# A change to a kernel

A Trainium2 kernel in Tile. Each change is traced through the code before it is run; then its result is given, and at the end why.

## The inputs

From the reference program:

~~~python
D_MODEL = 1024
BATCH = 1
SEQ = 512
DEPTH = 2
GRID_W = 64
CTX_LEN = 256
N_MIXERS = 4
MIX_CONV = 0
MIX_POOL = 1
MIX_MLA = 2
MIX_CHUNK = 3
BRANCH = D_MODEL
EPS = 1e-6
CONV_WIDTH = 31
POOL_WINDOWS = (2, 4, 8, 16)
POOL_GROUP = BRANCH // len(POOL_WINDOWS)
MLA_HEADS = D_MODEL // 128
MLA_NOPE = 128
MLA_ROPE = 64
MLA_V = 128
MLA_Q_RANK = 3 * D_MODEL // 8
MLA_KV_RANK = D_MODEL // 4
MLA_KVC = MLA_KV_RANK + MLA_ROPE
MLA_SCALE = (MLA_NOPE + MLA_ROPE) ** -0.5
ROPE_THETA = 10000.0
Q_BLOCK = 128
CHUNK = 128
CHUNK_GROUPS = 8
CHUNK_GC = BRANCH // CHUNK_GROUPS
DEPTH_2 = 1
SB_HEADS = 16
SB_HEAD_DIM = 64
SB_WIDTH = SB_HEADS * SB_HEAD_DIM
RET_HEADS = 4
RET_QK_DIM = 256
RET_V_DIM = 2 * RET_QK_DIM
RET_QK_WIDTH = RET_HEADS * RET_QK_DIM
RET_V_WIDTH = RET_HEADS * RET_V_DIM
N_BRANCH = 2
BLOCK = 128
D_FF = -(-8 * D_MODEL // (3 * 256)) * 256
ROPE_BASE = 10000.0
N_MOD = 6
IN_WIDTH = 3 * SB_WIDTH + 2 * RET_QK_WIDTH + 2 * RET_V_WIDTH + N_BRANCH * D_MODEL
def setup_inputs(seed=0):
    out = dict(first_inputs(seed))
    for name, value in second_inputs(seed + 1).items():
        if name != "x":
            out[name + "_2"] = value
    return out
def setup_inputs(seed=0):
    import zlib
    import numpy as np
    out = dict(_drawn_inputs(seed))
    spreads = {}
    factors = {'norm_g': 3.2,
     'b_mod': 5.792,
     'cv_db': 8.0,
     'cv_ln_g': 7.122,
     'cv_ln_b': 8.0,
     'pl_scale': 5.311,
     'g_norm1_2': 13.561,
     'b_branch_2': 62.926,
     'g_norm2_2': 13.07,
     'g_final_2': 8.145}
    for name, (base, spread) in spreads.items():
        noise = np.random.default_rng([zlib.crc32(name.encode()), seed]).standard_normal(out[name].shape)
        drawn = base * np.exp(spread * noise) if base else spread * noise
        out[name] = jnp.asarray(drawn.astype(out[name].dtype))
    for name, factor in factors.items():
        out[name] = (out[name] * factor).astype(out[name].dtype)
    return out
~~~

## The kernel

This version passes the check below.

~~~python
from contextlib import ExitStack
import numpy as np
import concourse.bass as bass
from concourse import mybir
from concourse._compat import with_exitstack
F32 = mybir.dt.float32
F32R = mybir.dt.float32r
AF = mybir.ActivationFunctionType
ALU = mybir.AluOpType
P = 128
T = 512
D = 1024
KC = D // P
DFF = 2816
NF = DFF // P
TAPS = 31
HALO = TAPS // 2
EPS = 1e-6
WINDOWS = (2, 4, 8, 16)
RET_HEADS = 4
BIG = -float(2.0 ** 100)
WIDE = T + 2 * 16
GB = 8
VEC = {}
_n = 0
for _name, _w in (
    ("norm_g0", 8), ("norm_g1", 8), ("b_mod0", 24), ("b_mod1", 24), ("dw", 8 * TAPS), ("db", 8), ("dwe", 256), ("dbe", 8),
    ("ln_g", 8), ("ln_b", 8), ("pl_scale", 8), ("b_ada", 48), ("g1", 8), ("g2", 8), ("gf", 8),
    ("b_br", 16),
):
    VEC[_name] = _n
    _n += _w
NVEC = _n
def of(name, pairs):
    return [(name, k, m) for k, m in pairs]
def blocks_m_major(ms, ks):
    return [(k, m) for m in ms for k in ks]
def blocks_k_major(ms, ks):
    return [(k, m) for k in ks for m in ms]
K8 = range(KC)
CV_FIRST = [0, 8, 1, 9, 2, 10]
CV_REST = [m for i in range(3, 8) for m in (i, 8 + i)] + list(range(16, 24))
TAIL = blocks_k_major(range(6), K8) + blocks_m_major((6, 7), K8)
GRP = [(k, 2 * g + m) for g in range(4) for m in range(2) for k in (2 * g, 2 * g + 1)]
SBQ, SBK, SBV, RQ, RK, RV, RG, BRS, BRR = 0, 8, 16, 24, 32, 40, 56, 72, 80
def wide(base, n=4):
    return [(k, base + i) for k in K8 for i in range(n)]
SB_ORDER = "q0 k0 q1 k1 v0 q2 k2 q3 k3 v1 q4 k4 q5 k5 v2 q6 k6 q7 k7 v3".split()
def in2(name, i):
    if name == "v":
        return wide(SBV + 2 * i, 2)
    if name in "qk":
        return blocks_m_major(((SBQ if name == "q" else SBK) + i,), K8)
    if name == "rqk":
        return blocks_m_major((RQ + 2 * i, RQ + 2 * i + 1, RK + 2 * i, RK + 2 * i + 1), K8)
    if name == "rv":
        return wide(RV + 4 * i)
    if name == "rg":
        return blocks_m_major(range(RG + 4 * i, RG + 4 * i + 4), K8)
    return blocks_m_major(range(BRS, BRS + 16), K8)
BLOCKS = of("cv_w_in", blocks_k_major(CV_FIRST, K8) + blocks_m_major(CV_REST, K8)) + of("cv_w_out", TAIL)
BLOCKS += of("pl_w_in", blocks_m_major(range(16), K8)) + of("pl_w_grp", GRP) + of("pl_w_out", TAIL)
for _w in SB_ORDER:
    BLOCKS += of("w_in_2", in2(_w[0], int(_w[1:])))
for _h in range(RET_HEADS):
    if _h == 0:
        BLOCKS += of("w_in_2", in2("rqk", 0) + in2("rg", 0) + in2("rv", 0))
        BLOCKS += of("w_proj_sb_2", blocks_m_major(K8, K8))
    else:
        BLOCKS += of("w_in_2", in2("rv", _h) + in2("rg", _h))
    BLOCKS += of("w_in_2", in2("rqk", _h + 1) if _h + 1 < RET_HEADS else in2("br", 0))
    BLOCKS += of("w_proj_ret_2", blocks_m_major(K8, range(4 * _h, 4 * _h + 4)))
BLOCKS += of("w_out_2", TAIL)
for _i in range(NF):
    BLOCKS += of("w_ffn_in_2", blocks_m_major((_i, NF + _i), K8))
BLOCKS += of("w_ffn_out_2", blocks_m_major(range(8), range(NF)))
LEAD = 2
@with_exitstack
def body(ctx: ExitStack, tc, ap, out):
    nc = tc.nc
    PS = bass.MemoryType.PSUM
    const = ctx.enter_context(tc.tile_pool(name="const", bufs=1))
    wst = ctx.enter_context(tc.tile_pool(name="wst", bufs=4))
    wsp = ctx.enter_context(tc.tile_pool(name="wsp", bufs=3))
    hp = ctx.enter_context(tc.tile_pool(name="hp", bufs=16))
    tiny = ctx.enter_context(tc.tile_pool(name="tiny", bufs=4))
    psm = ctx.enter_context(tc.tile_pool(name="psm", bufs=2, space=PS))
    psr = ctx.enter_context(tc.tile_pool(name="psr", bufs=2, space=PS))
    uid = [0]
    def nm(p):
        uid[0] += 1
        return f"{p}{uid[0]}"
    class Phase:
        def __init__(self, name, bufs):
            self.stack, self.name = ExitStack(), name
            self.pool = {}
            for t, n in bufs.items():
                kw = {"space": PS} if t in "zd" else {}
                self.pool[t] = self.stack.enter_context(tc.tile_pool(name=f"{name}_{t}", bufs=n, reuse_waits="tile", **kw))
        def close(self):
            self.stack.close()
    phase = [Phase("A", {"y": 5, "e": 9, "p": 3, "dg": 4, "v": 2, "c": 9, "a": 22, "g": 2, "z": 2, "d": 2})]
    def at(tag="a", dt=F32, n=T):
        return phase[0].pool[tag].tile([P, n], dt, tag=tag, name=nm(tag))
    def ht():
        return hp.tile([P, T], F32R, tag="h", name=nm("h"))
    def pm():
        return psm.tile([P, T], F32, tag="m", name=nm("m"))
    def pz():
        return at("z")
    def pr():
        return psr.tile([P, T], F32, tag="r", name=nm("r"))
    def f(x):
        return x.bitcast(F32)
    mm = nc.tensor.matmul
    V, A, G = nc.vector, nc.scalar, nc.gpsimd
    HALF = (slice(0, 64), slice(64, 128))
    vec = const.tile([P, NVEC], F32, name="vec")
    ident = const.tile([P, P], F32, name="ident")
    x = []
    with tc.high_priority(offset=10000):
        for k in range(KC):
            t = const.tile([P, T], F32, name=nm("x"))
            nc.sync.dma_start(out=t, in_=ap["xt"][k])
            x.append(t)
        nc.sync.dma_start(out=ident, in_=ap["cst"][:, 0:P])
        nc.sync.dma_start(out=vec, in_=ap["vec"])
    def vc(name, i, n=1):
        return vec[:, VEC[name] + i:VEC[name] + i + n]
    def silu_c(name):
        t = const.tile([P, D], F32, tag="cb", name=nm("cb"))
        nc.sync.dma_start(out=t, in_=ap[name].broadcast_to((P, D)))
        A.activation(out=t, in_=t, func=AF.Silu)
        return t
    with tc.high_priority(offset=10000):
        cb = [silu_c("c")]
    cst = at()
    nc.scalar.dma_start(out=cst, in_=ap["cst"])
    cstr = const.tile([P, 4 * P], F32R, name="cstr")
    V.tensor_copy(out=cstr, in_=cst)
    identr, tri, upper, mask = (cstr[:, i * P:(i + 1) * P] for i in range(4))
    ones1 = const.tile([P, 1], F32, name="ones1")
    V.memset(ones1, 1.0)
    avg = const.tile([P, P], F32, name="avg")
    V.memset(avg, 1.0 / P)
    halfn = const.tile([P, 4], F32, name="halfn")
    V.memset(halfn, -0.5)
    mod = const.tile([P, 96], F32, name="mod")
    b1 = const.tile([P, 32], F32, name="b1")
    V.tensor_scalar(out=b1[:, 0:8], in0=vc("b_mod0", 8, 8), scalar1=1.0, scalar2=None, op0=ALU.add)
    V.tensor_scalar(out=b1[:, 8:16], in0=vc("b_mod1", 8, 8), scalar1=1.0, scalar2=None, op0=ALU.add)
    V.tensor_scalar(out=b1[:, 16:24], in0=vc("b_ada", 8, 8), scalar1=1.0, scalar2=None, op0=ALU.add)
    V.tensor_scalar(out=b1[:, 24:32], in0=vc("b_ada", 32, 8), scalar1=1.0, scalar2=None, op0=ALU.add)
    def bias_of(j):
        if j < 24:
            return b1[:, j - 8:j - 7] if 8 <= j < 16 else vc("b_mod0", j)
        if j < 48:
            j -= 24
            return b1[:, j:j + 1] if 8 <= j < 16 else vc("b_mod1", j)
        j -= 48
        if 8 <= j < 16:
            return b1[:, j + 8:j + 9]
        if 32 <= j < 40:
            return b1[:, j - 8:j - 7]
        return vc("b_ada", j)
    done, pace = [0], [0]
    def gemv():
        i = done[0]
        if i >= 96:
            return
        done[0] += 1
        if i == 48:
            cb.append(silu_c("c_2"))
        j = MOD_ORDER[i]
        with tc.high_priority(offset=3000):
            t = at("g", F32, D) if "g" in phase[0].pool else wst.tile([P, D], F32, tag="w", name=nm("gw"))
            nc.sync.dma_start(out=t, in_=ap["wmod"][j])
        V.tensor_tensor_reduce(
            out=t, in0=t, in1=cb[-1], scale=1.0, scalar=bias_of(j),
            op0=ALU.mult, op1=ALU.add, accum_out=mod[:, j:j + 1])
    def need(n):
        while done[0] < n:
            gemv()
    at_block, loaded, groups = [0], [0], {}
    def group(g):
        while loaded[0] <= min(g + LEAD, len(BLOCKS) // GB - 1):
            n = loaded[0]
            loaded[0] += 1
            for _ in range(pace[0]):
                gemv()
            w = wst.tile([P, GB * P], F32, tag="w", name=nm("w"))
            with tc.high_priority(offset=3000):
                nc.sync.dma_start(out=w, in_=ap["weights"][n])
            hi = wsp.tile([P, GB * P], F32R, tag="hi", name=nm("whi"))
            lo = wsp.tile([P, GB * P], F32R, tag="lo", name=nm("wlo"))
            A.copy(out=hi, in_=w)
            V.tensor_sub(out=lo, in0=w, in1=f(hi))
            groups[n] = hi, lo
        return groups[g]
    def block(i, n=1):
        g, r = divmod(at_block[0] + i, GB)
        hi, lo = group(g)
        return hi[:, r * P:(r + n) * P], lo[:, r * P:(r + n) * P]
    def mm3(o, l, r, first, last):
        mm(o, l[0], r[0], start=first, stop=False)
        mm(o, l[0], r[1], start=False, stop=False)
        mm(o, l[1], r[0], start=False, stop=last)
    def cols(hl, a, b):
        return hl[0][:, a:b], hl[1][:, a:b]
    turn = [0]
    def acc():
        turn[0] += 1
        return pm() if turn[0] % 2 else pz()
    def lin(src, ms, kn, evac, halves=False, acc=acc):
        if not halves:
            for m in ms:
                o = acc()
                for k in range(kn):
                    mm3(o, block(0), src[k], k == 0, k == kn - 1)
                    at_block[0] += 1
                evac(m, o, 0, T)
            return
        for a in (0, T // 2):
            b = a + T // 2
            for i, m in enumerate(ms):
                o = acc()
                for k in range(kn):
                    mm3(o[:, a:b], block(i * kn + k), cols(src[k], a, b), k == 0, k == kn - 1)
                evac(m, o, a, b)
        at_block[0] += len(ms) * kn
    def lin_k(src, ms, kn, evac):
        os = [pm() if i < 2 else at("d") if i > 3 and "d" in phase[0].pool else pz() for i in range(len(ms))]
        for k in range(kn):
            s = src(k) if callable(src) else src[k]
            for i in range(len(ms)):
                mm3(os[i], block(0), s, k == 0, k == kn - 1)
                at_block[0] += 1
        for i, m in enumerate(ms):
            evac(m, os[i], 0, T)
    def split(src, scale=None, into=None, tag="a"):
        hi, lo = into or (at(tag, F32R), at(tag, F32R))
        if scale is None:
            A.copy(out=hi, in_=src)
            V.tensor_sub(out=lo, in0=src, in1=f(hi))
        else:
            A.mul(out=hi, in_=src, mul=scale)
            V.scalar_tensor_tensor(out=lo, in0=src, scalar=scale, in1=f(hi), op0=ALU.mult, op1=ALU.subtract)
        return hi, lo
    def split_in(t, a=0, b=T, into=None, eng=None, n=T, tag="a"):
        hi, lo = into or (at(tag, F32R, n), at(tag, F32R, n))
        V.tensor_copy(out=hi[:, a:b], in_=t[:, a:b])
        (eng or V).tensor_tensor(out=lo[:, a:b], in0=t[:, a:b], in1=f(hi[:, a:b]), op=ALU.subtract)
        return hi, lo
    class Stat:
        def __init__(self, eng):
            self.n, self.acc, self.eng = 0, None, eng
        def add(self, t):
            self.n += 1
            if self.n == 1:
                self.acc = t
                return
            n = self.acc
            self.eng.tensor_tensor(out=n, in0=self.acc, in1=t, op=ALU.add)
    def colsum(ps, c0, tiles, a, b):
        for j in range(a // P, b // P):
            for i, t in enumerate(tiles):
                mm(ps[:, c0 + j:c0 + j + 1], t[:, j * P:(j + 1) * P], ones1, start=i == 0, stop=i == len(tiles) - 1)
    def bcast(ps, r, a, b):
        for j in range(a // P, b // P):
            mm(ps[:, j * P:(j + 1) * P], r[:, j:j + 1].to_broadcast([P, P]), ident, start=True, stop=True)
    def rsqrt_mean(sq, n, a, b, rb, meanwhile=None):
        j0, j1 = a // P, b // P
        c = pr()
        colsum(c, 0, sq, a, b)
        v = tiny.tile([P, 4], F32, tag="v", name=nm("v"))
        V.tensor_scalar(out=v[:, j0:j1], in0=c[:, j0:j1], scalar1=1.0 / n, scalar2=EPS, op0=ALU.mult, op1=ALU.add)
        r = tiny.tile([P, 4], F32, tag="r", name=nm("r"))
        G.tensor_tensor(out=r[:, j0:j1], in0=v[:, j0:j1], in1=halfn[:, j0:j1], op=ALU.pow)
        if meanwhile:
            next(meanwhile)
        bcast(rb, r, a, b)
    class Norm:
        def __init__(self, gcol, shcol, tag, eng=G, n=5):
            self.g, self.sh, self.tag = gcol, shcol, tag
            self.sum, self.n = Stat(eng), n
            self.tail = {}
            self.h = {}
        def chunk(self, m, a, b):
            if m < self.n:
                t = at(self.tag)
                A.activation(out=t, in_=x[m], func=AF.Square)
                self.sum.add(t)
                return
            if m not in self.tail:
                self.tail[m] = at(self.tag)
            A.activation(out=self.tail[m][:, a:b], in_=x[m][:, a:b], func=AF.Square)
        def stat(self, a, b):
            self.rb = pr()
            rsqrt_mean([self.sum.acc, *self.tail.values()], D, a, b, self.rb)
        def finish(self, a, b):
            self.stat(a, b)
            for k in range(KC):
                self.make(k, a, b)
        def make(self, k, a, b, pool=False):
            if k not in self.h:
                self.h[k] = (ht(), ht())
            hi, lo = self.h[k]
            t = at(self.tag)[:, a:b]
            V.scalar_tensor_tensor(out=t, in0=x[k][:, a:b], scalar=self.g(k), in1=self.rb[:, a:b], op0=ALU.mult, op1=ALU.mult)
            A.activation(out=hi[:, a:b], in_=t, func=AF.Identity, bias=self.sh(k))
            if pool:
                A.activation(out=t, in_=t, func=AF.Identity, bias=self.sh(k))
                G.tensor_tensor(out=lo[:, a:b], in0=t, in1=f(hi[:, a:b]), op=ALU.subtract)
            else:
                V.scalar_tensor_tensor(out=lo[:, a:b], in0=t, scalar=self.sh(k), in1=f(hi[:, a:b]), op0=ALU.add, op1=ALU.subtract)
    geff = const.tile([P, 32], F32, name="geff")
    def make_geff(i, gname, sccol, k0=0, n=8):
        V.tensor_tensor(out=geff[:, 8 * i + k0:8 * i + k0 + n], in0=vc(gname, k0, n), in1=mod[:, sccol + k0:sccol + k0 + n], op=ALU.mult)
    n0 = Norm(lambda k: geff[:, k:k + 1], lambda k: mod[:, k:k + 1], "c")
    sq = []
    for k in range(KC):
        t = at("c")
        A.activation(out=t, in_=x[k], func=AF.Square)
        if k % 2:
            G.tensor_tensor(out=sq[-1], in0=sq[-1], in1=t, op=ALU.add)
        else:
            sq.append(t)
    n0.rb = pr()
    rsqrt_mean(sq, D, 0, T, n0.rb)
    dwr, dws = at("a", F32R, 256), at("a")
    A.copy(out=dwr, in_=vc("dwe", 0, 256))
    V.tensor_copy(out=dws[:, 0:256], in_=f(dwr))
    V.tensor_sub(out=dws[:, 256:512], in0=vc("dwe", 0, 256), in1=f(dwr))
    diag = const.tile([P, P // 2], F32, name="diag")
    V.tensor_tensor(out=diag, in0=ident[:, 0:P // 2], in1=ident[:, P // 2:P], op=ALU.add)
    def diagonals(i, g, n, eng):
        res = []
        for s in range(2):
            t = at("a" if i == ON_PE[0] else "dg", F32R)
            c = 256 * s + 64 * ON_PE.index(i) + 32 * g + 8 * n
            eng.tensor_tensor(
                out=t.rearrange("p (a b) -> p a b", a=8),
                in0=diag.unsqueeze(1).to_broadcast([P, 8, P // 2]),
                in1=dws[:, c:c + 8].unsqueeze(2).to_broadcast([P, 8, P // 2]), op=ALU.mult)
            res.append(t)
        return res
    early = []
    def h0(k):
        need(2 * k + 2)
        make_geff(0, "norm_g0", 8, k, 1)
        n0.make(k, 0, T, True)
        early.append(diagonals(ON_PE[0], k // 4, k % 4, G))
        return n0.h[k]
    WY = T + 2 * HALO
    H2 = T // 2
    WE = H2 + 16
    ytile, yc, cv = {}, {}, {}
    pending = {}
    sums = pr()
    summed = [0]
    shift = []
    def tap(i, j):
        c = VEC["dw"] + i * TAPS + j
        return vec[:, c:c + 1]
    def conv_vector(chunks):
        ys = [ytile.pop(i) for i in chunks]
        for i in chunks:
            cv[i] = at("d")
        for j in range(TAPS):
            for y, i in zip(ys, chunks):
                if j == 0:
                    V.tensor_scalar(out=cv[i], in0=y[:, 0:T], scalar1=tap(i, 0), scalar2=vc("db", i), op0=ALU.mult, op1=ALU.add)
                else:
                    V.scalar_tensor_tensor(out=cv[i], in0=y[:, j:j + T], scalar=tap(i, j), in1=cv[i], op0=ALU.mult, op1=ALU.add)
            yield
    def conv_pool(i):
        y, o = ytile.pop(i), at("v")
        A.activation(out=o, in_=y[:, 0:T], func=AF.Identity, scale=tap(i, 0), bias=vc("db", i))
        for j in range(1, TAPS):
            p = at("p")
            A.mul(out=p, in_=y[:, j:j + T], mul=tap(i, j))
            G.tensor_tensor(out=o, in0=o, in1=p, op=ALU.add)
            if j == TAPS - 1:
                cv[i] = o
            yield
    def conv_tensor(i):
        ys, o = ytile.pop(i), pz()
        for g in range(2):
            for n in range(4):
                dg = early.pop(0) if early else diagonals(i, g, n, G if i in DIAG_POOL else V)
                for j in range(4):
                    q = 15 - 4 * n - j
                    r = ys[g][0][:, q:q + H2], ys[g][1][:, q:q + H2]
                    mm3(o[:, g * H2:(g + 1) * H2], cols(dg, j * P, j * P + P), r, q == 15 and g == 0, q == 0 and g == 1)
                if g == 1 and n == 3:
                    cv[i] = o
                yield
    def conv_end(i, psum):
        v = cv.pop(i)
        if not shift:
            c = v
            if psum:
                c = at("c")
                A.copy(out=c, in_=v)
            m = pr()
            mm(m, avg, c, start=True, stop=True)
            s = at("a")
            A.copy(out=s, in_=m)
            shift.append(s)
        t = at("c")
        if i in ON_PE:
            for g in range(2):
                for p in range(2):
                    r = HALF[p]
                    V.scalar_tensor_tensor(
                        out=t[HALF[g], p:T:2], in0=v[r, g * H2:(g + 1) * H2], scalar=vc("dbe", 2 * ON_PE.index(i) + g)[r, :],
                        in1=shift[0][r, p:T:2], op0=ALU.add, op1=ALU.subtract)
        else:
            V.tensor_sub(out=t, in0=v, in1=shift[0])
        yc[i] = t
        q = at("c")
        A.activation(out=q, in_=t, func=AF.Square)
        for c, w in enumerate((t, q)):
            for j in range(4):
                mm(sums[:, 4 * c + j:4 * c + j + 1], w[:, j * P:(j + 1) * P], ones1, start=summed[0] == 0, stop=summed[0] >= 56, skip_group_check=True)
                summed[0] += 1
    def ev_in(m, o, a, b):
        if m < 8:
            pending[m] = o
            return
        if m < 16:
            i = m - 8
            s = at()
            A.activation(out=s, in_=o, func=AF.Sigmoid)
            v = pending.pop(i)
            if i in ON_PE:
                ytile[i] = []
                for g in range(2):
                    y = at("e", F32, WE)
                    V.memset(y[:, 0:8], 0.0)
                    V.memset(y[:, 7 + H2:WE], 0.0)
                    for p in range(2):
                        V.tensor_tensor(out=y[HALF[p], 7 + p:7 + p + H2], in0=v[HALF[g], p:T:2], in1=s[HALF[g], p:T:2], op=ALU.mult)
                    ytile[i].append(split_in(y, 0, WE, n=WE, tag="e"))
                return
            y = at("y", F32, WY)
            V.memset(y[:, 0:HALO], 0.0)
            V.memset(y[:, HALO + T:WY], 0.0)
            V.tensor_tensor(out=y[:, HALO:HALO + T], in0=v, in1=s, op=ALU.mult)
            ytile[i] = y
            return
        t = at()
        A.activation(out=t, in_=o, func=AF.Silu)
        pending[m] = t
    def chain(make, chunks):
        for i in chunks:
            yield from make(i)
    running = {"P": chain(conv_pool, ON_POOL), "E": chain(conv_tensor, ON_PE), "V": conv_vector(ON_DVE)}
    def advance(kind, n):
        for _ in range(n):
            next(running[kind], 0)
    with tc.manual_schedule(engines={mybir.EngineType.Activation, mybir.EngineType.Pool}):
        lin_k(h0, CV_FIRST, KC, ev_in)
        for act in PLAN:
            kind, i = act[0], int(act[1:])
            if kind == "l":
                lin(n0.h, (i,), KC, ev_in)
                advance("P", 4)
                advance("V", 2)
            elif kind == "s":
                for _ in range(i):
                    advance("E", 1)
                    advance("P", 1)
                advance("V", i // 2)
            elif kind in "PV":
                advance(kind, i)
            elif kind == "+":
                pace[0] = i
            else:
                conv_end(i, kind == "A")
    need(24)
    st = sums
    mean = tiny.tile([P, 4], F32, tag="v", name=nm("mean"))
    V.tensor_scalar(out=mean, in0=st[:, 0:4], scalar1=1.0 / D, scalar2=None, op0=ALU.mult)
    msq = tiny.tile([P, 4], F32, tag="v2", name=nm("msq"))
    V.tensor_tensor(out=msq, in0=mean, in1=mean, op=ALU.mult)
    var = tiny.tile([P, 4], F32, tag="v3", name=nm("var"))
    V.scalar_tensor_tensor(out=var, in0=st[:, 4:8], scalar=1.0 / D, in1=msq, op0=ALU.mult, op1=ALU.subtract)
    V.tensor_scalar(out=var, in0=var, scalar1=EPS, scalar2=None, op0=ALU.add)
    rl = tiny.tile([P, 4], F32, tag="r", name=nm("rl"))
    G.tensor_tensor(out=rl, in0=var, in1=halfn, op=ALU.pow)
    mr = tiny.tile([P, 4], F32, tag="r2", name=nm("mr"))
    V.scalar_tensor_tensor(out=mr, in0=mean, scalar=-1.0, in1=rl, op0=ALU.mult, op1=ALU.mult)
    rb, mb = pr(), pr()
    bcast(rb, rl, 0, T)
    bcast(mb, mr, 0, T)
    def z0(k):
        t = yc.pop(k)
        V.tensor_tensor(out=t, in0=t, in1=rb, op=ALU.mult)
        V.tensor_tensor(out=t, in0=t, in1=mb, op=ALU.add)
        A.activation(out=t, in_=t, func=AF.Silu, scale=vc("ln_g", k), bias=vc("ln_b", k))
        (V if k < 2 else G).tensor_tensor(out=t, in0=t, in1=pending.pop(16 + k), op=ALU.mult)
        return split_in(t)
    def residual(gate, norm):
        def ev(m, o, a, b):
            V.scalar_tensor_tensor(out=x[m][:, a:b], in0=o[:, a:b], scalar=gate(m), in1=x[m][:, a:b], op0=ALU.mult, op1=ALU.add)
            if norm is not None:
                norm.chunk(m, a, b)
                if m == 7:
                    norm.finish(a, b)
        return ev
    zs = [None] * KC
    def z0c(k):
        zs[k] = z0(k)
        return zs[k]
    pace[0] = 2
    n1 = Norm(lambda k: geff[:, 8 + k:9 + k], lambda k: mod[:, 24 + k:25 + k], "c")
    ev = residual(lambda m: mod[:, 16 + m:17 + m], n1)
    lin_k(z0c, range(6), KC, ev)
    need(40)
    make_geff(1, "norm_g1", 32)
    pace[0] = 1
    lin(zs, (6, 7), KC, ev, halves=True)
    cnt = []
    for i in range(4):
        t = at("v" if i < 2 else "p")
        nc.scalar.dma_start(out=t, in_=ap["cnt"][i])
        cnt.append(t)
    pooled, sg = {}, {}
    def pool_chunk(m, v):
        w = WINDOWS[m // 2]
        W = T + 16
        cur, n = v, 1
        while n < w:
            s = at("y", F32, W)
            G.tensor_tensor(out=s[:, 0:W - 2 * n + 1], in0=cur[:, 0:W - 2 * n + 1], in1=cur[:, n:W - n + 1], op=ALU.add)
            cur, n = s, 2 * n
        t = at("c")
        G.tensor_tensor(out=t, in0=cur[:, 8 - w // 2:8 - w // 2 + T], in1=cnt[m // 2], op=ALU.mult)
        V.tensor_sub(out=t, in0=t, in1=v[:, 8:8 + T])
        pooled[m] = split_in(t)
    vt = {}
    def ev_pl(m, o, a, b):
        if m < 8:
            if m not in vt:
                vt[m] = at("y", F32, T + 16)
                V.memset(vt[m][:, 0:8], 0.0)
                V.memset(vt[m][:, 8 + T:16 + T], 0.0)
            A.copy(out=vt[m][:, 8 + a:8 + b], in_=o[:, a:b])
            if b == T:
                pool_chunk(m, vt.pop(m))
        else:
            t = at()
            A.activation(out=t, in_=o, func=AF.Silu)
            sg[m - 8] = t
    lin(n1.h, (0, 1), KC, ev_pl, halves=True)
    lin(n1.h, range(2, 16), KC, ev_pl)
    need(64)
    make_geff(2, "g1", 56)
    z1 = [None] * KC
    def ev_g(m, o, a, b):
        t = at("c")
        V.scalar_tensor_tensor(out=t, in0=o, scalar=vc("pl_scale", m), in1=sg.pop(m), op0=ALU.mult, op1=ALU.mult)
        z1[m] = split_in(t)
    for g in range(4):
        lin([pooled[2 * g], pooled[2 * g + 1]], (2 * g, 2 * g + 1), 2, ev_g)
    n2 = Norm(lambda k: geff[:, 16 + k:17 + k], lambda k: mod[:, 48 + k:49 + k], "c")
    ev = residual(lambda m: mod[:, 40 + m:41 + m], n2)
    lin_k(z1, range(6), KC, ev)
    lin(z1, (6, 7), KC, ev, halves=True)
    phase[0].close()
    phase[0] = Phase("B", {"o": 8, "s": 22, "a": 24, "z": 4})
    h = n2.h
    BANKS = ([(0, 0, T)], [(1, 0, T - P), (3, T - P, P)], [(2, 0, 2 * P)])
    WHERE = {j: (n, off, w) for n, bank in enumerate(BANKS) for j, off, w in bank}
    q_, k_, v_, osb = {}, {}, {}, []
    def lin_in(m):
        o = pm()
        for k in range(KC):
            mm3(o, block(0), h[k], k == 0, k == KC - 1)
            at_block[0] += 1
            if k == KC // 2 - 1:
                yield
        return o
    def sb_lin(w):
        i = int(w[1:])
        if w[0] == "v":
            v_[i] = [at("a", F32R) for _ in range(4)]
            for j in range(4):
                o = pm()
                for k in range(KC):
                    wh, wl = block(2 * k, 2)
                    hh, hl = cols(h[k], j * P, j * P + P)
                    mm(o[:, 0:2 * P], hh, wh, start=k == 0, stop=False)
                    mm(o[:, 0:2 * P], hh, wl, start=False, stop=False)
                    mm(o[:, 0:2 * P], hl, wh, start=False, stop=k == KC - 1)
                t = v_[i][j].rearrange("p (h s d) -> p h s d", h=4, s=2)
                split(o[:, 0:2 * P].rearrange("p (h d) -> p h d", h=4), into=(t[:, :, 0, :], t[:, :, 1, :]))
                if j == 3:
                    at_block[0] += 2 * KC
                yield
            return
        o = yield from lin_in((SBQ if w[0] == "q" else SBK) + i)
        if w[0] == "q":
            q_[i] = sb_q(o)
        else:
            k_[i] = sb_k(o)
        yield
    def sb_q(o):
        res = []
        for a, b in (HALF, HALF[::-1]):
            t = at("a", F32R)
            A.mul(out=t[a], in_=o[a], mul=0.125)
            V.scalar_tensor_tensor(out=t[b], in0=o[a], scalar=0.125, in1=f(t[a]), op0=ALU.mult, op1=ALU.subtract)
            res.append(t)
        return res
    def sb_k(o):
        res, lo = [], at("a", F32R)
        for a, b in (HALF, HALF[::-1]):
            t = at("a", F32R)
            A.copy(out=t[a], in_=o[a])
            V.tensor_sub(out=lo[a], in0=o[a], in1=f(t[a]))
            V.tensor_copy(out=t[b], in_=f(t[a]))
            res.append(t)
        return res, lo
    def sb_scores(hd):
        i, r = hd // 2, HALF[hd % 2]
        q, kh, kl = q_[i][hd % 2], k_[i][0][hd % 2], k_[i][1]
        zs, sp = {}, {}
        for n in (1, 2, 0):
            bank = BANKS[n]
            z = pz() if n < 2 else pr()
            w = bank[-1][1] + bank[-1][2]
            for bi, (j, off, wj) in enumerate(bank):
                o = z[:, off:off + wj]
                mm(o, kh[:, j * P:j * P + P], q[:, j * P:T], start=bi == 0, stop=False, skip_group_check=True)
                mm(o, kl[r, j * P:j * P + P], q[r, j * P:T], start=False, stop=False, skip_group_check=True)
            if len(bank) == 2:
                m2 = z.rearrange("p (a b) -> p a b", a=4)[:, 0:4:3, :]
                mm(m2, identr, mask.unsqueeze(1).to_broadcast([P, 2, P]), start=False, stop=True, skip_group_check=True)
            else:
                mm(z[:, 0:P], identr, mask, start=False, stop=True, skip_group_check=True)
            zs[n] = z, w
        ts = {}
        for n, (z, w) in zs.items():
            t = at("s")
            V.tensor_scalar(out=t[:, 0:w], in0=z[:, 0:w], scalar1=40.0, scalar2=None, op0=ALU.min)
            A.activation(out=t[:, 0:w], in_=t[:, 0:w], func=AF.Exp)
            A.activation(out=t[:, 0:w], in_=t[:, 0:w], func=AF.Ln, bias=1.0)
            V.tensor_tensor(out=t[:, 0:w], in0=z[:, 0:w], in1=t[:, 0:w], op=ALU.max)
            ts[n] = t
            for j in {1: (), 2: (2, 1), 0: (0,)}[n]:
                (n1, o1, w1), (n2, o2, w2) = WHERE[j], WHERE[j + 1]
                t1 = ts[n1][:, o1 + P:o1 + w1]
                V.tensor_tensor(out=t1, in0=t1, in1=ts[n2][:, o2:o2 + w2], op=ALU.add)
            for n1 in {1: (), 2: (2, 1), 0: (0,)}[n]:
                sp[n1] = split_in(ts[n1], 0, zs[n1][1], eng=G, tag="s")
        return zs, sp
    def sb_weights(zs, sp):
        for part in range(2):
            for n, (z, w) in zs.items():
                mm(z[:, 0:w], tri, sp[n][part][:, 0:w], start=False, stop=True, skip_group_check=True)
            for j in (2, 1, 0):
                (n1, o1, w1), (n2, o2, w2) = WHERE[j], WHERE[j + 1]
                mm(zs[n1][0][:, o1 + P:o1 + w1], upper, sp[n2][part][:, o2:o2 + w2], start=False, stop=True, skip_group_check=True)
        aa = {}
        for n, (z, w) in zs.items():
            e = at("s")
            A.activation(out=e[:, 0:w], in_=z[:, 0:w], func=AF.Exp)
            aa[n] = split_in(e, 0, w, eng=G, tag="s")
        return aa
    def sb_out(hd, aa):
        i, r = hd // 2, HALF[hd % 2]
        o = pm()
        for j in range(4):
            n, off, w = WHERE[j]
            v = v_[i // 2][j][:, hd % 4 * P:hd % 4 * P + P]
            for p in range(2):
                mm(o[:, j * P:T], v, aa[n][p][:, off:off + w], start=j == 0 and p == 0, stop=j == 3 and p == 1)
        if hd % 2 == 0:
            osb.append(at("o"))
        t = osb[i][r, :]
        A.copy(out=t, in_=o[HALF[1 - hd % 2], :])
        V.tensor_tensor(out=t, in0=o[r, :], in1=t, op=ALU.add)
    rot = []
    def ret_qk(hd):
        if not rot:
            for i in range(2):
                rot.append(at("s"))
                nc.scalar.dma_start(out=rot[i], in_=ap["rot"][i])
        res = []
        for base in (RQ, RK):
            m = [at("s") for _ in range(4)]
            for c in range(2):
                o = yield from lin_in(base + 2 * hd + c)
                for i in range(2):
                    V.tensor_tensor(out=m[2 * i + c], in0=o, in1=rot[(i + c) % 2], op=ALU.mult)
                if c == 1:
                    G.tensor_tensor(out=m[0], in0=m[0], in1=m[1], op=ALU.subtract)
                    G.tensor_tensor(out=m[2], in0=m[2], in1=m[3], op=ALU.add)
                    res.append((split_in(m[0]), split_in(m[2])))
                yield
        ret_in[hd] = res
    ret_in = {}
    def fill_all():
        for w in SB_ORDER:
            yield from sb_lin(w)
        yield from ret_qk(0)
        for e in range(4):
            o = yield from lin_in(RG + e)
            gate0.append(at("s"))
            V.tensor_copy(out=gate0[-1], in_=o)
            yield
    gate0 = []
    fill = fill_all()
    def go(n):
        for _ in range(n):
            next(fill, 0)
    pace[0] = 0
    go(4)
    tc.keep_in_program_order(A.preload_act_table_set("natural_log_exp_and_others"))
    cur = [sb_scores(0), sb_scores(1)]
    go(8)
    last = None
    for hd in range(16):
        if last:
            sb_out(*last)
        last = hd, sb_weights(*cur.pop(0))
        go(1)
        if hd < 14:
            cur.append(sb_scores(hd + 2))
        go(2 if hd < 12 else 3 if hd < 15 else 1)
    sb_out(*last)
    go(99)
    pace[0] = 1
    def ret_gate(hd):
        sg = []
        def ev(m, o, a, b):
            t = at("s")
            A.activation(out=t, in_=o, func=AF.Silu)
            sg.append(t)
        lin(h, range(RG + 4 * hd, RG + 4 * hd + 4), KC, ev)
        return sg
    def lin_tok():
        os = [pm() if j < 2 else pz() for j in range(4)]
        for k in range(KC):
            wh, wl = block(0, 4)
            at_block[0] += 4
            for j, o in enumerate(os):
                hh, hl = cols(h[k], j * P, j * P + P)
                mm(o, hh, wh, start=k == 0, stop=False)
                mm(o, hh, wl, start=False, stop=False)
                mm(o, hl, wh, start=False, stop=k == KC - 1)
        return [split(o) for o in os]
    def ret_scores(hd, q, k_):
        dec = at("s")
        nc.scalar.dma_start(out=dec, in_=ap["dec"][hd])
        sc = {}
        for bank in BANKS:
            z = pz()
            n = bank[-1][1] + bank[-1][2]
            for bi, (j, off, w) in enumerate(bank):
                o = z[:, off:off + w]
                for c in range(2):
                    kl, ql = cols(k_[c], j * P, j * P + P), cols(q[c], j * P, T)
                    mm(o, kl[0], ql[0], start=bi == 0 and c == 0, stop=False, skip_group_check=True)
                    mm(o, kl[0], ql[1], start=False, stop=False, skip_group_check=True)
                    mm(o, kl[1], ql[0], start=False, stop=c == 1, skip_group_check=True)
            t = at("s")
            for j, off, w in bank:
                V.tensor_tensor(out=t[:, off:off + w], in0=z[:, off:off + w], in1=dec[:, 0:w], op=ALU.mult)
            s = split_in(t, 0, n, tag="s")
            for j, off, w in bank:
                sc[j] = cols(s, off, off + w)
        return sc
    def ret_out(sc, v, sg, meanwhile):
        sq = Stat(G)
        oo = []
        for e in range(4):
            o = pz()
            for j in range(4):
                vl = cols(v[j], e * P, e * P + P)
                mm(o[:, j * P:T], vl[0], sc[j][0], start=j == 0, stop=False)
                mm(o[:, j * P:T], vl[0], sc[j][1], start=False, stop=False)
                mm(o[:, j * P:T], vl[1], sc[j][0], start=False, stop=j == 3)
            oo.append(at("s"))
            V.tensor_copy(out=oo[e], in_=o)
            q2 = at("s")
            A.activation(out=q2, in_=o, func=AF.Square)
            sq.add(q2)
        rb = pr()
        next(meanwhile)
        rsqrt_mean([sq.acc], 512, 0, T, rb, meanwhile)
        for e in range(4):
            V.tensor_tensor(out=oo[e], in0=oo[e], in1=rb, op=ALU.mult)
            G.tensor_tensor(out=oo[e], in0=oo[e], in1=sg[e], op=ALU.mult)
        res = [split_in(t) for t in oo]
        for _ in meanwhile:
            pass
        return res
    def ev_sb(m, o, a, b):
        psb[m] = at()
        A.copy(out=psb[m], in_=o)
    def ev_ret(m, o, a, b):
        if m not in pret:
            pret[m] = at("o")
            A.copy(out=pret[m], in_=o)
        else:
            V.tensor_tensor(out=pret[m], in0=o, in1=pret[m], op=ALU.add)
    gret, merged = {}, [None] * KC
    def ev_br(m, o, a, b):
        t = at("s")
        A.activation(out=t, in_=o, func=AF.Sigmoid, bias=vc("b_br", m - BRS))
        if m < BRR:
            G.tensor_tensor(out=psb[m - BRS], in0=t, in1=psb[m - BRS], op=ALU.mult)
        else:
            gret[m - BRR] = t
    def ev_last(m, o, a, b):
        t = pret.pop(m)
        V.tensor_tensor(out=t, in0=o, in1=t, op=ALU.add)
        V.tensor_tensor(out=t, in0=t, in1=gret.pop(m), op=ALU.mult)
        V.tensor_tensor(out=t, in0=t, in1=psb.pop(m), op=ALU.add)
        merged[m] = split_in(t)
    def ret_branches():
        for m in range(BRS, BRS + 16):
            lin(h, (m,), KC, ev_br)
            yield
    def pairwise(steps):
        for i, _ in enumerate(steps):
            if i % 2:
                yield
    psb, pret = {}, {}
    for hd in range(RET_HEADS):
        q, k_ = ret_in.pop(hd)
        if hd == 0:
            osb = [split_in(osb[i], into=(at("o" if i else "s", F32R), at("s", F32R))) for i in range(KC)]
        v = lin_tok()
        sc = ret_scores(hd, q, k_)
        if hd == 0:
            lin(osb, range(8), KC, ev_sb)
            sg = gate0
            for t in sg:
                tc.keep_in_program_order(A.activation(out=t, in_=t, func=AF.Silu))
        else:
            sg = ret_gate(hd)
        res = ret_out(sc, v, sg, pairwise(ret_qk(hd + 1)) if hd < RET_HEADS - 1 else ret_branches())
        del sc, v, sg
        if hd < RET_HEADS - 1:
            lin(res, range(8), 4, ev_ret)
        else:
            lin(res, range(8), 4, ev_last)
    need(96)
    make_geff(3, "g2", 80)
    n3 = Norm(lambda k: geff[:, 24 + k:25 + k], lambda k: mod[:, 72 + k:73 + k], "s")
    ev = residual(lambda m: mod[:, 64 + m:65 + m], n3)
    lin_k(merged, range(6), KC, ev)
    lin(merged, (6, 7), KC, ev, halves=True)
    phase[0].close()
    phase[0] = Phase("C", {"c": 9, "a": 44, "z": 4})
    h = n3.h
    u2 = [None] * NF
    sil = {}
    def ev_f(m, o, a, b):
        if m < NF:
            if m not in sil:
                sil[m] = at("c")
            A.activation(out=sil[m][:, a:b], in_=o[:, a:b], func=AF.Silu)
            return
        i = m - NF
        t = sil[i]
        V.tensor_tensor(out=t[:, a:b], in0=o[:, a:b], in1=t[:, a:b], op=ALU.mult)
        u2[i] = split_in(t, a, b, u2[i])
    lin(h, (0, NF), KC, ev_f, halves=True)
    for i in range(1, NF):
        lin(h, (i, NF + i), KC, ev_f)
    fin = Norm(None, None, "c")
    def fin_finish(a, b):
        fin.stat(a, b)
        for k in range(KC):
            t = at("c")
            V.scalar_tensor_tensor(out=t[:, a:b], in0=x[k][:, a:b], scalar=vc("gf", k), in1=fin.rb[:, a:b], op0=ALU.mult, op1=ALU.mult)
            nc.sync.dma_start(out=out[k, :, a:b], in_=t[:, a:b])
    fin.finish = fin_finish
    ev = residual(lambda m: mod[:, 88 + m:89 + m], fin)
    lin(u2, range(7), NF, ev)
    lin(u2, (7,), NF, ev, halves=True)
    phase[0].close()
ON_DVE, ON_POOL, ON_PE, DIAG_POOL = (0, 2), (1, 3), (4, 5, 6, 7), (6,)
PLAN = (
    "P2 V1 l3 l11 l4 l12 l5 s2 l13 s2 l6 s2 l14 s2 C1 C4 l7 l15 l16 l17 l18 +1 s4 C3 A0 A2 l19 s4 C5 s4 l20 s4 C6 s4 s4 C7 "
    "l21 l22 l23"
).split()
MOD_ORDER = []
for _i in range(8):
    MOD_ORDER += [_i, 8 + _i]
MOD_ORDER += list(range(16, 96))
def columns(v):
    return np.ascontiguousarray(np.asarray(v, np.float32).reshape(-1, P).T)
def tables():
    i = np.arange(P)
    ident = np.eye(P)
    tri = -(i[:, None] >= i[None, :]).astype(np.float64)
    upper = -(i[:, None] < i[None, :]).astype(np.float64)
    mask = np.where(i[:, None] >= i[None, :], BIG, 0.0)
    cst = np.concatenate([ident, tri, upper, mask], 1).astype(np.float32)
    t = np.arange(T)
    cnt = np.stack([1.0 / (np.minimum(t + w // 2, T) - np.maximum(t - w // 2, 0)) for w in WINDOWS])
    cnt = np.ascontiguousarray(np.broadcast_to(cnt[:, None], (4, P, T))).astype(np.float32)
    gamma = 1.0 - 2.0 ** (-5.0 - np.arange(RET_HEADS))
    diff = t[None, :] - i[:, None]
    dec = np.stack([np.where(diff >= 0, g ** np.maximum(diff, 0), 0.0) / 16.0 for g in gamma]).astype(np.float32)
    inv = (np.float32(10000.0) ** (-np.arange(0, 256, 2, dtype=np.float32) / np.float32(256))).astype(np.float32)
    ang = (inv[:, None] * t[None, :].astype(np.float32)).astype(np.float64)
    rot = np.stack([np.cos(ang), np.sin(ang)]).astype(np.float32)
    return {"cst": cst, "cnt": cnt, "dec": dec, "rot": rot}
def taps_by_half(dw, db):
    w = np.zeros((2, P // 2, len(ON_PE), 2, 32), np.float32)
    for n, i in enumerate(ON_PE):
        t = np.ascontiguousarray(dw[:, i * P:(i + 1) * P].T).reshape(2, P // 2, TAPS).transpose(1, 0, 2)[:, :, ::-1]
        w[0, :, n, :, 1:32] = t
        w[1, :, n, :, 0:31] = t
    b = np.stack([db.reshape(8, 2, P // 2)[i] for i in ON_PE]).reshape(2 * len(ON_PE), P // 2).T
    return w.reshape(P, -1), np.concatenate([b, b], 0)
def arrays_of(i):
    i = {k: np.asarray(v) for k, v in i.items()}
    a = {}
    a["xt"] = np.ascontiguousarray(i["x"][0].T).reshape(KC, P, T)
    a["c"], a["c_2"] = i["c"].reshape(1, D), i["c_2"].reshape(1, D)
    wm = np.concatenate([i["w_mod"][0].T, i["w_mod"][1].T, i["w_ada_2"][0].T], 0).reshape(96, P, D)
    a["wmod"] = np.ascontiguousarray(wm)
    dw = i["cv_dw"][0]
    a["vec"] = np.concatenate([
        columns(i["norm_g"][0]), columns(i["norm_g"][1]), columns(i["b_mod"][0]), columns(i["b_mod"][1]),
        np.ascontiguousarray(dw.T.reshape(8, P, TAPS).transpose(1, 0, 2)).reshape(P, 8 * TAPS),
        columns(i["cv_db"][0]), *taps_by_half(dw, i["cv_db"][0]), columns(i["cv_ln_g"][0]), columns(i["cv_ln_b"][0]), columns(i["pl_scale"][0]),
        columns(i["b_ada_2"][0]), columns(i["g_norm1_2"][0]), columns(i["g_norm2_2"][0]), columns(i["g_final_2"]),
        columns(i["b_branch_2"][0]),
    ], 1)
    w = {n: i[n][0].reshape(i[n].shape[1] // P, P, -1, P) for n in dict.fromkeys(b[0] for b in BLOCKS) if n != "pl_w_grp"}
    g = i["pl_w_grp"][0].reshape(4, 2, P, 2, P)
    b = np.stack([g[m // 2, k % 2, :, m % 2, :] if n == "pl_w_grp" else w[n][k, :, m, :] for n, k, m in BLOCKS])
    a["weights"] = np.ascontiguousarray(b.reshape(-1, GB, P, P).transpose(0, 2, 1, 3)).reshape(-1, P, GB * P)
    a.update(tables())
    return a
def kernel(**inputs):
    import concourse.bacc as bacc
    import concourse.tile as tile
    from concourse.bass_utils import run_bass_kernel_spmd
    nc = bacc.Bacc("TRN2", target_bir_lowering=False, num_devices=1)
    arrays = arrays_of(inputs)
    ap = {n: nc.dram_tensor(f"in_{n}", a.shape, mybir.dt.from_np(a.dtype), kind="ExternalInput").ap() for n, a in arrays.items()}
    out = nc.dram_tensor("out_x", (KC, P, T), F32, kind="ExternalOutput").ap()
    with tile.TileContext(nc) as tc:
        body(tc, ap, out)
    r = run_bass_kernel_spmd(nc, [{f"in_{n}": a for n, a in arrays.items()}], core_ids=[0])
    got = np.asarray(r.results[0]["out_x"])
    return np.ascontiguousarray(got.reshape(D, T).T).reshape(1, T, D)
~~~

## The check

Each version is built for the chip and then run in the instruction-level simulator with its race detector on. The run must end, and the outputs must be finite and agree with the reference within bounds. A version can fail by a data race, a semaphore race, a deadlock, NaN or inf, wrong values, a read of memory that it has not written, or a refusal by the build. The simulator fills memory that was never written with NaN and refuses most reads of bytes that still belong to an earlier tile. Tile gives a tile its slot at its first write; tiles of one tag take their slots in the order in which the code first writes them, while other ready work may be reordered; a deadlock over slots is found when the kernel is built.

## Change 1, to the kernel above

~~~diff
--- before.py
+++ after.py
@@ -99,7 +99,7 @@
                 self.pool[t] = self.stack.enter_context(tc.tile_pool(name=f"{name}_{t}", bufs=n, reuse_waits="tile", **kw))
         def close(self):
             self.stack.close()
-    phase = [Phase("A", {"y": 5, "e": 9, "p": 3, "dg": 4, "v": 2, "c": 9, "a": 22, "g": 2, "z": 2, "d": 2})]
+    phase = [Phase("A", {"y": 4, "e": 14, "p": 3, "dg": 4, "v": 2, "c": 9, "a": 20, "g": 2, "z": 2, "d": 2})]
     def at(tag="a", dt=F32, n=T):
         return phase[0].pool[tag].tile([P, n], dt, tag=tag, name=nm(tag))
     def ht():
@@ -118,7 +118,7 @@
     vec = const.tile([P, NVEC], F32, name="vec")
     ident = const.tile([P, P], F32, name="ident")
     x = []
-    with tc.high_priority(offset=10000):
+    with tc.high_priority(offset=20000):
         for k in range(KC):
             t = const.tile([P, T], F32, name=nm("x"))
             nc.sync.dma_start(out=t, in_=ap["xt"][k])
@@ -181,9 +181,9 @@
     def need(n):
         while done[0] < n:
             gemv()
-    at_block, loaded, groups = [0], [0], {}
+    at_block, loaded, groups, lead = [0], [0], {}, [LEAD]
     def group(g):
-        while loaded[0] <= min(g + LEAD, len(BLOCKS) // GB - 1):
+        while loaded[0] <= min(g + lead[0], len(BLOCKS) // GB - 1):
             n = loaded[0]
             loaded[0] += 1
             for _ in range(pace[0]):
@@ -262,9 +262,10 @@
             n = self.acc
             self.eng.tensor_tensor(out=n, in0=self.acc, in1=t, op=ALU.add)
     def colsum(ps, c0, tiles, a, b):
-        for j in range(a // P, b // P):
-            for i, t in enumerate(tiles):
-                mm(ps[:, c0 + j:c0 + j + 1], t[:, j * P:(j + 1) * P], ones1, start=i == 0, stop=i == len(tiles) - 1)
+        for i, t in enumerate(tiles):
+            for j in range(a // P, b // P):
+                first = i == 0 and j == a // P
+                mm(ps[:, c0 + j:c0 + j + 1], t[:, j * P:(j + 1) * P], ones1, start=first, stop=i == len(tiles) - 1, skip_group_check=True)
     def bcast(ps, r, a, b):
         for j in range(a // P, b // P):
             mm(ps[:, j * P:(j + 1) * P], r[:, j:j + 1].to_broadcast([P, P]), ident, start=True, stop=True)
@@ -316,17 +317,6 @@
     geff = const.tile([P, 32], F32, name="geff")
     def make_geff(i, gname, sccol, k0=0, n=8):
         V.tensor_tensor(out=geff[:, 8 * i + k0:8 * i + k0 + n], in0=vc(gname, k0, n), in1=mod[:, sccol + k0:sccol + k0 + n], op=ALU.mult)
-    n0 = Norm(lambda k: geff[:, k:k + 1], lambda k: mod[:, k:k + 1], "c")
-    sq = []
-    for k in range(KC):
-        t = at("c")
-        A.activation(out=t, in_=x[k], func=AF.Square)
-        if k % 2:
-            G.tensor_tensor(out=sq[-1], in0=sq[-1], in1=t, op=ALU.add)
-        else:
-            sq.append(t)
-    n0.rb = pr()
-    rsqrt_mean(sq, D, 0, T, n0.rb)
     dwr, dws = at("a", F32R, 256), at("a")
     A.copy(out=dwr, in_=vc("dwe", 0, 256))
     V.tensor_copy(out=dws[:, 0:256], in_=f(dwr))
@@ -346,9 +336,10 @@
         return res
     early = []
     def h0(k):
-        need(2 * k + 2)
         make_geff(0, "norm_g0", 8, k, 1)
         n0.make(k, 0, T, True)
+        block(0)
+        need(min(2 * k + 4, 16))
         early.append(diagonals(ON_PE[0], k // 4, k % 4, G))
         return n0.h[k]
     WY = T + 2 * HALO
@@ -459,8 +450,22 @@
     def advance(kind, n):
         for _ in range(n):
             next(running[kind], 0)
-    with tc.manual_schedule(engines={mybir.EngineType.Activation, mybir.EngineType.Pool}):
+    lead[0] = 1
+    with tc.manual_schedule(engines=HAND):
+        n0 = Norm(lambda k: geff[:, k:k + 1], lambda k: mod[:, k:k + 1], "c")
+        sq = []
+        for k in range(KC):
+            t = at("c")
+            A.activation(out=t, in_=x[k], func=AF.Square)
+            if k in (1, 3, 5):
+                G.tensor_tensor(out=sq[-1], in0=sq[-1], in1=t, op=ALU.add)
+            else:
+                sq.append(t)
+        n0.rb = pr()
+        need(2)
+        rsqrt_mean(sq, D, 0, T, n0.rb)
         lin_k(h0, CV_FIRST, KC, ev_in)
+        lead[0] = LEAD
         for act in PLAN:
             kind, i = act[0], int(act[1:])
             if kind == "l":
@@ -885,6 +890,7 @@
     lin(u2, range(7), NF, ev)
     lin(u2, (7,), NF, ev, halves=True)
     phase[0].close()
+HAND = {getattr(mybir.EngineType, e) for e in ("Activation", "Pool", "DVE", "PE")}
 ON_DVE, ON_POOL, ON_PE, DIAG_POOL = (0, 2), (1, 3), (4, 5, 6, 7), (6,)
 PLAN = (
     "P2 V1 l3 l11 l4 l12 l5 s2 l13 s2 l6 s2 l14 s2 C1 C4 l7 l15 l16 l17 l18 +1 s4 C3 A0 A2 l19 s4 C5 s4 l20 s4 C6 s4 s4 C7 "
~~~

### Trace

1. Hunks in order.
- Phase A: y 5→4, e 9→14, a 22→20.
- Priority of the x, ident and vec loads 10000→20000.
- `lead` replaces `LEAD` in `group`; tags w (4), hi, lo (3 each).
- `colsum`: loops swapped, one `start` per psr tile.
- n0 squares and `rsqrt_mean` removed from before `dwr`.
- `h0`: `need` moved after `make`, `block(0)` added.
- n0 block placed inside `manual_schedule`, 5 tiles in `sq`, `need(2)`; lead 1, then 2.
- `HAND` adds DVE and PE to Activation and Pool. The trace takes these four as held to program order; the builder's lines for it are not printed.

2. `colsum`. Trip i=0, j=0 has `start=True`, clearing the written-bits of the bank. Trips j=1..3 overwrite on clear bits, and i≥1 accumulates. For a=256, b=512, `first` falls on j=2. Can another group clear the bank midway? `c = pr()` is its own tile, padded to one bank. The Trainium skill, "PSUM — Partial Sum Buffer", gives this idiom for disjoint columns, which `c0 + j` are. Sums: sq = [0+1, 2+3, 4+5, 6, 7], all eight chunks.

3. mod. `MOD_ORDER` runs 0,8,1,9,… `h0(k)` reads columns k and 8+k, so it needs 2k+2 gemvs. k=0: `need(2)`. `h0(k-1)` ends with min(2k+2,16): 4 for k=1, 10 for k=4, 16 for k=7. Every read follows its writer. `block(0)` does not move `at_block`.

4. psr (2 slots). `sums = pr()` is now called first, but it is first written in `conv_end` at C1. First writes: c, n0.rb, then m at C1 (c is dead), then sums (rb still feeds nothing after h0(7), so it is free). Two live at most. Tag c (9): 5 kept, plus 1 odd tile, plus t in `make`, fits.

5. SBUF per partition. y loses 2168 B padded; e gains 5×1088; a loses 4096. Net about −0.8 KiB.

6. Weights. wst has 4 slots. With lead 1, group(g) loads up to g+1. With lead 2, groups g, g+1, g+2 take the three hi slots. In the manual block, the copy for g+2 reuses g−1's slot, whose matmuls precede it in program order. The jump at l3 (block 48, g=6) loads 7 if needed and 8; live 6,7,8. Within `lin_k`, k=1 covers blocks 6..11 (groups 0,1); group 2 loads at block 8. Group 3 loads at block 16 and needs group 0 released, last read at block 7. In the manual block, no wait for the weights points backwards. Tag g (2): each tile is released by its own reduce.

7. Tag y (4). ev_in of m=8,9,10,11 writes y0..y3: four, all held through the convolution. `pool_chunk` w=16: v plus s1..s4; s3 and s4 reuse the slots of earlier s tiles, so at most 3 are needed. In the halves call, vt0 and vt1 plus s for w=2 make 3. A later vt memset waits only on G and V work of the earlier chunk. Does V block itself? The memset of vt[m+1] may precede the `tensor_sub` that frees vt[m], but the s slots are freed by G alone, and this section is outside the manual block.

8. Tag a (20), program order. Live: cst (freed by the early copy), dwr (freed), dws, 16 early tiles: 17. Sigmoid s for m=8,9,10,11 is released by its V mult at once: peak 18. l12: s, 18. s2, s2 pop four pairs, s2 after l14 two more. C1 adds shift. l16–l18 add three. Peak 18 of 20. Layer 1: dws dies after the last diagonals, shift after C7. pending 8, plus zs growing by 2 while pending shrinks by 1: 16. Pooled 16 plus sg 8 would be 24, against 22 in the passing code, so this count needs resolving.

9. Resolving it. `lin(n1.h, range(2,16))` issues m=2..7, giving pooled 0..7, two `at("a", F32R)` each: 16 tiles. Then m=8..15 each give `t = at()`, Silu, stored in `sg`: 8 tiles. `pooled` is read only by the group matmuls; `sg.pop(m)` occurs in `ev_g`, after them. The group weights come after block 128 of pl_w_in. Outside the manual block ready work may be reordered, so the question is which tiles must be live together under first-write order: pooled hi/lo ×16, sg0..7, then z1.
- Group g matmuls need pooled 2g, 2g+1 and the GRP weights: 16 blocks, two weight groups N, N+1. Each pl_w_in chunk m is one weight group, and N follows m=15.
- hi of group N is written after hi of m=15 and needs the slot of m=13 released, i.e. the matmuls of m=13 done. Group N+1 needs m=14's done.
- The matmuls of m=13 need a PSUM tile. `acc` alternates pm and pz (2 slots each), so m=13 needs the evacuation of m=9 done: sg0 and sg1 must exist or at least sg1, and by order both. That is 16+2 = 18 a-tiles.
- The group matmul outputs are also from `acc`, first-written after m=14 and m=15 in their tags. Output A (group 0, m=0) shares a tag with m=14 and m=12: two slots, so it needs m=12 evacuated: sg0..sg4, 16+5 = 21. Output B (m=1) shares with m=15 and m=13, and needs m=13 evacuated: sg0..sg5, 22.
- pooled 0 and 1 are read by both A and B (`GRP`: k in 2g, 2g+1 for each m). They are released only after B's matmuls. So 16+6 = 22 tiles of tag a must be live together. This matches the passing constant 22 exactly.

10. With a=20. Tiles 1–16 are pooled, 17–20 are sg0..sg3. sg4 (m=12) waits for a slot. Could another a tile free? zs, dws and shift are already dead; only pooled and sg hold slots. sg0 is freed by `ev_g` m=0, after output A. A needs the PSUM slot of m=12, which is released only by `A.activation(out=t, in_=o, func=AF.Silu)` into sg4. Does m=14's slot help? Its evacuation writes sg6, first-written after sg4. For B, m=13 and m=15 hold both slots, waiting on sg5 and sg7. `ev_pl` uses `at()` and `split_in(t)` uses the default `tag="a"`; the diff changes neither. `cnt` uses v and p, so it adds nothing. The cycle is closed: sg4 waits for a slot, the slot waits for a group matmul, and that matmul waits for sg4.

11. Remaining places. Tag e grows, loosening ytile. With DVE and PE in program order, a `dg` write on V reuses a slot whose matmuls were issued two steps before; that wait points forward.

12. Weighing. `colsum`, the mod order and tag y close. The slot cycle in step 10 follows from first-write order in tags a, m and z, and holds on every schedule. A slot deadlock is found at build, so it is expected to come before any simulated fault. The forecast is a deadlock.

Verdict before the run: it deadlocks (chance of passing: 7 in 100).

### Result

The version deadlocked.

~~~text
DeadlockException: Deadlock detected!
Tile a621_3317 (needed by I-3318, InstActivation from kernel.py::559) is waiting for a slot of tag 'a' of pool 'A_a' (bufs=20); all of that tag's slots are held by a512_2791, a513_2792, a517_2826, a518_2827, a528_2875, a529_2876, a539_2924, a540_2925, a551_2975, a552_2976, a563_3026, a564_3027, a577_3082, a578_3083, a590_3135, a591_3136, a597_3173, a603_3209, a609_3245, a615_3281.
Tile m646_3446 (needed by I-3456, InstMatmult from kernel.py::205) is waiting for a slot of tag 'm' of pool 'psm' (bufs=2); all of that tag's slots are held by m616_3283, m628_3355.
Tile z654_3468 (needed by I-3469, InstMatmult from kernel.py::205) is waiting for a slot of tag 'z' of pool 'A_z' (bufs=2); all of that tag's slots are held by z622_3319, z634_3391.
Tile whi669_3513 (needed by I-3515, InstTensorCopy from kernel.py::196) is waiting for a slot of tag 'hi' of pool 'wsp' (bufs=3); all of that tag's slots are held by whi631_3361, whi637_3397, whi649_3452.
Tile w705_3676 (needed by I-3677, InstDMACopy from kernel.py::193) is waiting for a slot of tag 'w' of pool 'wst' (bufs=4); all of that tag's slots are held by w668_3511, w693_3577, w697_3610, w701_3643.
If the tiles on a line above must be live at the same time, raise bufs= for their tag or give some of them another tag.
  line 959, in kernel: with tile.TileContext(nc) as tc:
~~~

## Trying a fix

Step 10 found this. a621_3317 is its sg4, a597 to a615 are sg0 to sg3, and m616 is the output of m=12, which m646 waits behind. `dg`, idle after the convolution, can hold four gates; restoring a to 22 would exceed SBUF beside e at 14.

~~~diff
--- before.py
+++ after.py
@@ -556,5 +556,5 @@
                 pool_chunk(m, vt.pop(m))
         else:
-            t = at()
+            t = at("dg" if m < 12 else "a")
             A.activation(out=t, in_=o, func=AF.Silu)
             sg[m - 8] = t
~~~

Sixteen pooled tiles and sg4 to sg7 now fill exactly 20 slots of a, while sg0 to sg3 fill the 4 of dg. Both outputs of group 0 can run without a new a tile, and then free four for z1. SBUF totals are unchanged. The last diagonals release dg earlier. The main remaining risk is a race or wrong values that the deadlock hid, from `colsum` or the wider manual block. Chance of passing: 86 in 100.

The patched version passed the check.

The run confirms that four gates in `dg` let the build order the program and the check pass. The patch cures the fault: live tiles now fit their slots. It was not run on a chip. It keeps every line of the change and gives up only the later free use of `dg` by other tiles. The claim that a=22 "would exceed SBUF" was counted, not run, and no hunk was tested alone.

## Why change 1 failed

The rule is Tile's, and the message states its remedy: a tile holds its slot from first write to the end of its last access, read or write, first writes within a tag keep code order, and tiles that must live together must fit `bufs`. Before the change, 22 slots covered the 21 that the pool layer needs (counted from the code, not run), so each PSUM evacuation found a slot and the group matmuls could free others.

On a chip. The build stops while the instructions are being ordered, so no program exists and nothing reaches a chip.

The trace in hindsight. Step 10 decided it, and its cycle holds.

Step 9: "22 tiles of tag a must be live together" is false. After the first group output, `ev_g` frees `sg` 0, whose slot serves `sg` 5, so the count is 16+5 = 21 (not run). Also, `range(2,16)` "giving pooled 0..7" gives 2..7; the halves call gives 0 and 1.

Step 8: "s2 after l14 two more" totals six pairs. Up to l14's, `PLAN` has four `s2`, which pop all eight; the peak of 18 stands.

Step 5: 2168 B is 542×4, the size of a `y` tile before any padding; the net of about −0.8 KiB stands.

Steps 1, 6, 8 and 11 rested on unprinted `manual_schedule` behaviour. The patched version keeps `HAND`, `colsum`, y=4 and the `need` order and passes the check. No second fault showed.

To carry over. When a change lowers `bufs` of a tag shared across a whole phase, count live tiles in every stage that uses the tag, not just the edited one. Where PSUM evacuations write into that tag, follow whether the matmuls that free its slots can still get a PSUM slot.
